# A change to a kernel

A Trainium2 kernel in raw Bass. Each change is traced through the code before it is run; then its result is given, and at the end why.

## The inputs

From the reference program:

~~~python
D_MODEL = 1024
BATCH = 1
SEQ = 512
DEPTH = 1
EPS = 1e-6
CHUNK = 128
SSD_INNER = D_MODEL
SSD_HEADDIM = 64
SSD_HEADS = SSD_INNER // SSD_HEADDIM
SSD_GROUPS = 2
SSD_STATE = 128
SSD_CONV = 4
SSD_CONV_DIM = SSD_INNER + 2 * SSD_GROUPS * SSD_STATE
LRU_WIDTH = D_MODEL
LRU_BLOCKS = 4
LRU_BLOCK = LRU_WIDTH // LRU_BLOCKS
LRU_CONV = 4
LRU_C = 8.0
RET_HEADS = 4
RET_QK_DIM = D_MODEL // (2 * RET_HEADS)
RET_V_DIM = D_MODEL // RET_HEADS
RET_WIDTH = RET_HEADS * RET_V_DIM
ROPE_BASE = 10000.0
FFN_DIM = 3 * D_MODEL
FFN_CONV = 3
N_BRANCHES = 3
IN_SPLITS = (SSD_INNER, SSD_CONV_DIM, SSD_HEADS, LRU_WIDTH, LRU_WIDTH,
             RET_HEADS * RET_QK_DIM, RET_HEADS * RET_QK_DIM, RET_WIDTH, RET_WIDTH,
             N_BRANCHES * D_MODEL)
IN_PROJ_DIM = sum(IN_SPLITS)
DEPTH_2 = 2
N_A_LAYERS = DEPTH_2 // 2
N_B_LAYERS = DEPTH_2 - N_A_LAYERS
D_FF = 2816
FFN_HALF = 0.5
MEM_TOKENS = 256
MEM_HEADS = 4
MEM_HEAD_DIM = 64
MEM_WIDTH = MEM_HEADS * MEM_HEAD_DIM
def setup_inputs(seed=0):
    out = dict(first_inputs(seed))
    for name, value in second_inputs(seed + 1).items():
        if name != "x":
            out[name + "_2"] = value
    return out
def setup_inputs(seed=0):
    import zlib
    import numpy as np
    out = dict(_drawn_inputs(seed))
    spreads = {}
    factors = {'ssd_conv_b': 2.708,
     'ssd_norm': 3.94,
     'lru_b_a': 8.0,
     'lru_b_i': 8.0,
     'norm_ffn': 2.726,
     'ffn_conv_b': 3.8,
     'mem_norm_g_2': 8.0,
     'g_mem_q_2': 8.0,
     'g_mem_k_2': 8.0,
     'g_q_lora_2': 8.0,
     'g_q_nope_2': 8.0,
     'g_q_rope_2': 8.0,
     'kv_norm_g_2': 8.0,
     'g_ckv_2': 8.0,
     'g_k_nope_2': 8.0,
     'g_k_rope_2': 8.0}
    for name, (base, spread) in spreads.items():
        noise = np.random.default_rng([zlib.crc32(name.encode()), seed]).standard_normal(out[name].shape)
        drawn = base * np.exp(spread * noise) if base else spread * noise
        out[name] = __import__('jax').numpy.asarray(drawn.astype(out[name].dtype))
    for name, factor in factors.items():
        out[name] = (out[name] * factor).astype(out[name].dtype)
    return out
~~~

## The kernel

This version passes the check below. Parts that the changes do not touch are left out, as marked.

~~~python
from contextlib import ExitStack
import numpy as np
import concourse.bass as bass
from concourse import mybir
F32 = mybir.dt.float32
F32R = mybir.dt.float32r
I32 = mybir.dt.int32
ALU = mybir.AluOpType
ACT = mybir.ActivationFunctionType
AX = mybir.AxisListType
P = 128
S = 512
D = 1024
DT = D // P
CH = S // P
EPS = 1e-6
KB = 8
RAW, HL = 4, 2
BANKS = 4
AUX = 4
SSD_HEADS, SSD_P, SSD_GROUPS = 16, 64, 2
XBC = 12
LRU_BLOCKS, LRU_C = 4, 8.0
RET_HEADS, RET_DK = 4, 128
F1 = 24
F2 = 22
MEM, MEM_HEADS, MEM_D = 256, 4, 64
MLA_HEADS, QK_DIM = 6, 192
# ... lines 29 to 35 stand in the diff
    ("lru_x", 8, 8, 0), ("gate1", 8, 8, 0), ("lru", 12, 24, 8), ("xbc", 12, 12, 0), ("dt", 1, 1, 0),
    ("br1", 8, 8, 8), ("ssd_y", 8, 16, 8), ("z", 8, 8, 8), ("v", 8, 8, 0), ("br0", 8, 8, 8),
    ("qk", 8, 8, 0), ("g", 8, 8, 0), ("ret_y", 8, 16, 8), ("br2", 8, 8, 8),
# ... lines 39 to 55 left out
ST, PANELS = schedule()
POOL_RUNS = {"first": (3, ST["br0"].n), "retention": (ST["g"].n + 1, ST["br2"].n),
# ... lines 58 to 78 left out
    for rooted, (name, tiles, dim, cols, by_scalar, slots) in enumerate(SMALL_NORMS):
        n = SmallNorm()
        n.tiles, n.dim, n.cols, n.by_scalar, n.heads = tiles, dim, cols, by_scalar, P // dim if dim < P else 1
# ... lines 82 to 84 left out
        first = 8 * (rooted % 8)
# ... lines 86 to 94 left out
    ("mem_norm_g_2", 16), ("g_mem_q_2", 2), ("g_mem_k_2", 2), ("conv_w_2", 18), ("g_q_lora_2", 3),
    ("g_q_nope_2", 1), ("g_q_rope_2", 1), ("kv_norm_g_2", 8), ("g_ckv_2", 2), ("g_k_nope_2", 1), ("g_k_rope_2", 1),
    ("inv_freq", 1),
# ... lines 98 to 104 stand in the diff
    if i is None:
        return buf[:, c]
    return buf[:, bass.ds(i * step + c, 1)].rearrange("p a n -> p (a n)")
def col(vec, c, i, step):
    return vec[:, c:c + 1] if i is None else vec[:, bass.ds(i * step + c, 1)]
class Attention:
    def __init__(self, sems, heads, chunks, u0, t0, width, scale, pairs, probs, p_tok, scores, turned, outs, lag, stat,
# ... lines 112 to 114 left out
        self.heads, self.chunks, self.u0, self.t0, self.width, self.scale = heads, chunks, u0, t0, width, scale
        self.pairs, self.probs, self.p_tok, self.scores, self.turned = pairs, probs, p_tok, scores, turned
        self.outs, self.lag, self.stat, self.cat = outs, lag, stat, cat
        self.per_head = CH // chunks
# ... lines 119 to 129 left out
class Steps:
    def __init__(self, sem):
        self.sem, self.n, self.reg = sem, 0, None
    def up(self, ins):
        ins.then_inc(self.sem, 1)
# ... lines 135 to 142 left out
def build(nc, A, out):
    with ExitStack() as ctx:
        def sb(stack, name, shape, dt=F32):
            return stack.enter_context(nc.sbuf_tensor(name, shape, dt))
        def sem(name):
            return ctx.enter_context(nc.semaphore(name))
# ... lines 149 to 151 left out
        h_hi = sb(ctx, "h_hi", [P, DT, S], F32R)
        h_lo = sb(ctx, "h_lo", [P, DT, S], F32R)
        x = sb(ctx, "x", [P, DT, S])
        stage = sb(ctx, "stage", [P, 2, S])
        tmp = sb(ctx, "tmp", [P, 4, S])
        cpad = sb(ctx, "cpad", [P, 2, S + 4])
        acc = sb(ctx, "acc", [P, S])
        rstd = sb(ctx, "rstd", [P, S])
# ... lines 160 to 166 stand in the diff
            with ExitStack() as r1:
                xb = sb(r1, "xb", [P, DT, S])
                xb_hi = sb(r1, "xb_hi", [P, DT, S], F32R)
# ... lines 170 to 178 stand in the diff
                sgl = sb(r1, "sgl", [P, DT, S])
            with ExitStack() as r1:
                x_in = sb(r1, "x_in", [P, DT, S])
                mg_hi = sb(r1, "mg_hi", [P, DT, S], F32R)
                mg_lo = sb(r1, "mg_lo", [P, DT, S], F32R)
            r1 = one.enter_context(ExitStack())
            sb(r1, "region1", [P, 3 * DT, S])
            with ExitStack() as r2:
                br_hi = sb(r2, "br_hi", [P, DT, S], F32R)
                br_lo = sb(r2, "br_lo", [P, DT, S], F32R)
                with ExitStack() as r3:
                    sg = sb(r3, "sg", [P, DT, S])
                with ExitStack() as r3:
                    scores = sb(r3, "ret_scores", [P, 2, CAUSAL])
# ... lines 193 to 201 stand in the diff
        with ExitStack() as m:
            mid1_hi = sb(m, "mid1_hi", [P, F1, S], F32R)
            mid1_lo = sb(m, "mid1_lo", [P, F1, S], F32R)
# ... lines 205 to 236 left out
                    mem_probs = sb(a, "mem_probs", [P, 2, S])
                    mem_p_tok = sb(a, "mem_p_tok", [P, 2, MEM // P, S])
        ps = ctx.enter_context(nc.psum_tensor("ps", [P, 8, S], F32))
# ... lines 240 to 245 stand in the diff
        mem_k1, mem_v1 = (spare[:, j].rearrange("p (a n) -> p a n", n=MEM) for j in range(2))
        mem_vt1 = rstd[:].rearrange("p (a n) -> p a n", n=MEM)
        cq_hi, cq_lo = h_hi[:, 0:3], h_lo[:, 0:3]
# ... lines 249 to 264 left out
        consts_ready = sem("consts_ready")
# ... lines 266 to 269 left out
        drained = sem("drained")
        posted = sem("posted")
# ... lines 272 to 278 left out
        aux_done = sem("aux_done")
        aux_used = sem("aux_used")
# ... lines 281 to 284 left out
        sp_exp = sem("sp_exp")
        lru_gate = sem("lru_gate")
        lam_ready = sem("lam_ready")
        act_done = sem("act_done")
# ... lines 289 to 294 stand in the diff
        ret_scored = sem("ret_scored")
        ret_masked = sem("ret_masked")
        ret_done = sem("ret_done")
# ... lines 298 to 315 left out
        mem_att = [
            Attention(mem_sems, MEM_HEADS, 2, 0, 0, all_keys, MEM_D ** -0.5, True, probs, p_tok, (ps[:, 5], ps[:, 6]),
                      (ps[:, 7],), (ps[:, 4],), 1, 80, lambda t: (cat_hi[:, CONV_T + t], cat_lo[:, CONV_T + t])),
            Attention(mem_sems, MEM_HEADS, 2, MEM_HEADS * CH // 2, MEM_HEADS // 2, all_keys, MEM_D ** -0.5, True, mem_probs,
# ... lines 320 to 326 left out
        mla_rest = Attention(mla_sems, MLA_HEADS - BESIDE, 1, BESIDE * CH, BESIDE, causal_keys, QK_DIM ** -0.5, False, probs,
# ... lines 328 to 332 left out
        IDENT, ONES = mat["ident"], mat["ones"]
        eps_col = small[:, 160:161]
        whole = [(5, 0), (6, 0), (7, 0), (6, WIDTH[1])]
        def bank(t):
            return ps[:, t % BANKS]
        def vcol(name, c, i=None, step=0):
            return col(vec, VCOL[name] + c, i, step)
# ... lines 340 to 342 left out
        def repeat(eng, name, group, body, steps=None, peel=False, cut=None):
            times = ST[name].tiles // group
            tail = int(ST[name].n + ST[name].panels == PANELS)
# ... lines 346 to 437 left out
        def _(pe):
# ... lines 439 to 452 left out
            def tile_part(n, t, hi, lo, part, parts, ktiles, i=None, nstep=0, tstep=0, ready=None, cols=S, more=None,
                          between=None):
                pe.wait_ge(lo_of(n), at(split_count(n), i, nstep))
                if part == 0:
                    bank_free(t, i, tstep)
                ks = range(part * KB, min(part * KB + KB, ktiles))
                for k in ks:
                    if between and k == between[0]:
                        between[1]()
                    if ready:
                        pe.wait_ge(ready[0], ready[1](k))
                    if more and more[1](k):
                        pe.wait_ge(more[0], more[1](k))
                    mm = three(bank(t)[:, 0:cols], *blocks(n, k - part * KB), hi[:, k], lo[:, k],
                               k == 0, k == ktiles - 1)
                mm.then_inc(panel_done, 1)
            def gemm(name, hi, lo, ready=None, ktiles=KB, groups=None, after_first=None, more=None,
                     between=None):
                st, parts = ST[name], -(-ktiles // KB)
                def body(i, o):
                    first = i is not None or o == 0
                    for b in range(4):
                        for part in range(parts):
                            start = first and b == 0
                            tile_part(st.n + (4 * o + b) * parts + part, st.t + 4 * o + b, hi, lo, part, parts, ktiles,
                                      i, 4 * parts, 4, ready if start else None, more=more if start else None,
                                      between=between if start else None)
                        if after_first and i is None and o == b == 0:
                            after_first()
                if groups is None:
                    repeat(pe, name, 4, body, peel=after_first is not None)
                for o in groups or ():
                    body(None, o)
# ... lines 486 to 501 left out
            def aux_tile():
                if aux[0] >= 4:
                    pe.wait_ge(aux_used, aux[0] - 3)
                if norms[0]:
                    pe.wait_ge(rms_done, norms[0])
                aux[0] += 1
                return ps[:, AUX + (aux[0] - 1) % 4]
# ... lines 509 to 557 left out
            def att_value(a, value, hd):
                tile, first, last = a.tile(hd)
# ... lines 560 to 565 left out
            def att_unit(a, score, value, u):
                pe.wait_ge(a.prob_ready, a.u0 + u + 1)
                if u >= len(a.turned):
                    pe.wait_ge(a.pt_copied, a.u0 + u - len(a.turned) + 1)
# ... lines 570 to 591 left out
            for b in range(LRU_BLOCKS):
# ... lines 593 to 599 left out
                                   k == 0, k == 1)
                mm.then_inc(panel_done, 1)
                for j in range(2):
# ... lines 603 to 661 stand in the diff
            gemm("v", h_hi, h_lo, groups=[1])
            gemm("br0", br_hi, br_lo, (h_ready, h_tile))
            gemm("qk", h_hi, h_lo)
            for j in range(DT):
                tile_part(ST["g"].n + j, ST["g"].t + j, h_hi, h_lo, 0, 1, KB)
                dst = aux_tile()
                pe.wait_ge(drained, ST["qk"].t + j + 1)
                nc.tensor.matmul(dst, mat["pair_turn"], qk[:, j], start=True, stop=True).then_inc(aux_done, 1)
                dst = aux_tile()
                pe.wait_ge(drained, ST["v"].t + j + 1)
                for c in range(CH):
                    mm = nc.tensor.transpose(dst[:, P * c:P * c + P], sgl[:, j, P * c:P * c + P], IDENT)
                mm.then_inc(aux_done, 1)
            st = ST["ret_y"]
            pe.wait_ge(aux_used, aux[0])
# ... lines 677 to 685 left out
            for hd in range(RET_HEADS):
# ... lines 687 to 689 left out
                for j in range(2):
# ... lines 691 to 693 left out
                    for c in range(CH):
                        mm = nc.tensor.matmul(bank(t)[:, P * c:S], v_tok[:, c, f:f + P],
                                              scores[:, hd % 2, OFF[c]:OFF[c] + WIDTH[c]], start=c == 0, stop=True,
                                              skip_group_check=c > 0)
# ... lines 698 to 709 left out
            def half(hd):
# ... lines 711 to 805 left out
            def turn(tile):
                nc.tensor.matmul(aux_tile(), mat["half_turn"], tile, start=True, stop=True).then_inc(aux_done, 1)
# ... lines 808 to 831 left out
            pe.wait_ge(drained, ST["wo1"].t)
# ... lines 833 to 835 left out
            for j in range(MLA_HEADS // 2):
                normalised("qr2" if j == 2 else "qr1")
                turn(q_rope[:, j])
            def mla_score(dst, unit):
                hd, lc = unit // CH, unit % CH
# ... lines 841 to 847 stand in the diff
                    mm = nc.tensor.matmul(dst[:, P * c:S], v_mla[:, c, P * hd:P * hd + P], p_tok[:, hd % 2, c, P * c:S],
                                          start=c == 0, stop=True, skip_group_check=c > 0)
                return mm
# ... lines 851 to 869 left out
        def _(act):
            norms, aux = [0], [0]
            def split(n, i=None, step=0):
                if n >= PANELS:
                    return
                r = n % RAW
                act.wait_ge(w_loaded[r], at(16 * (n // RAW + 1), i, 4 * step))
                if n >= HL:
                    act.wait_ge(panel_done, at(n - HL + 1, i, step))
                nc.scalar.activation(w_hi[:, n % HL], raw[:, r], ACT.Copy).then_inc(hi_ready, 1)
            def drain(n, t, dst, i=None, step=0, tstep=0, func=ACT.Copy, rows=slice(0, P), cols=S, bias=0.0):
                act.wait_ge(panel_done, at(n + 1, i, step))
                nc.scalar.activation(dst, bank(t)[rows, 0:cols], func, bias=bias).then_inc(drained, 1)
# ... lines 883 to 886 left out
            def gemm(name, dst, func=ACT.Copy, parts=1, groups=None):
                st = ST[name]
                def body(i, o):
                    for b in range(4):
                        for part in range(parts):
                            n = st.n + (4 * o + b) * parts + part
                            split(n + 1, i, 4 * parts)
                        drain(n, st.t + 4 * o + b, dst(4 * o + b, i), i, 4 * parts, 4, func)
                if groups is None:
                    repeat(act, name, 4, body)
                for o in groups or ():
                    body(None, o)
# ... lines 899 to 933 left out
            def att_unit(a, u):
# ... lines 935 to 938 left out
                for e in range(a.chunks):
                    ins = nc.scalar.activation(a.prob(u)[:, w * e:w * e + w], a.scores[u % a.ahead][:, w * e:w * e + w],
# ... lines 941 to 966 left out
            for b in range(LRU_BLOCKS):
                n, t = st.n + 3 * b, st.t + 6 * b
                split(n + 1)
                for m in range(2):
                    if b:
                        act.wait_ge(posted, st.s + 2 * b - 1 + m)
                    for g, name in enumerate(("lru_b_a", "lru_b_i")):
                        drain(n, t + 2 * m + g, tmp[:, m + 2 * g], func=ACT.Sigmoid, bias=vcol(name, 2 * b + m))
                    act.wait_ge(drained, t + 2 * m + 1)
# ... lines 976 to 978 left out
                for m in range(2):
                    act.wait_ge(lru_gate, 4 * b + m + 1)
                    nc.scalar.activation(spare[:, m], tmp[:, m], ACT.Sqrt).then_inc(lru_gate, 1)
                for j in range(2):
                    if j:
                        split(n + 3)
                    drain(n + 1 + j, t + 4 + j, stage_slot(st.s + 2 * b + j), func=ACT.Gelu_apprx_tanh)
            st = ST["xbc"]
            pad_of = to_pad("xbc")
            def silu(c, i=None):
                act.wait_ge(conv_done, at(CV["xbc"] + c + 1, i, 4))
                tile = pick(xbc, c, i, 4)
                nc.scalar.activation(tile, tile, ACT.Silu).then_inc(act_done, 1)
            def xbc_body(i, o):
                for b in range(4):
                    c = 4 * o + b
                    split(st.n + c + 1, i, 4)
                    drain(st.n + c, st.t + c, pad_of(c, i), i, 4, 4)
                    if c >= 2:
                        silu(c - 2, i)
            repeat(act, "xbc", 4, xbc_body, peel=True)
            n, t = ST["dt"].n, ST["dt"].t
# ... lines 1001 to 1031 stand in the diff
            act.wait_ge(drained, st.t + st.tiles)
            for o in range(2):
                half = sg[:, 4 * o:4 * o + 4]
                if o == 0:
                    nc.scalar.activation(half, half, ACT.Sigmoid).then_inc(gate0_ready, 1)
# ... lines 1037 to 1039 left out
                if o == 1:
                    nc.scalar.activation(half, half, ACT.Sigmoid).then_inc(gate0_ready, 1)
# ... lines 1042 to 1044 left out
            for j in range(DT):
                split(st.n + j + 1)
                aux[0] += 2
                act.wait_ge(aux_done, aux[0])
                drain(st.n + j, st.t + j, sgl[:, j], func=ACT.Silu)
            st = ST["ret_y"]
            for hd in range(RET_HEADS):
                split(st.n + 2 * hd + 1)
                for j in range(2):
# ... lines 1054 to 1056 left out
                    nc.scalar.activation(dst, bank(t), ACT.Copy).then_inc(drained, 1)
                for j in range(2):
                    k = 2 * hd + j
                    drain(st.n + k, st.t + 4 * hd + 2 + j, qk[:, hd + 4 * j], func=ACT.Sigmoid)
# ... lines 1061 to 1199 left out
        def _(dve):
# ... lines 1201 to 1203 left out
            def done(ins):
                steps.up(ins)
                dve.wait_ge(dve_step, steps.value())
            def split(n, i=None, step=0):
                if n >= PANELS or split_by_pool(n):
                    return
                dve.wait_ge(hi_ready, at(n + 1, i, step))
                v.tensor_tensor(w_lo[:, n % HL], raw[:, n % RAW], w_hi[:, n % HL].bitcast(F32), ALU.subtract)\
                    .then_inc(lo_ready, 1)
            def halves(hi, lo, src, sem=None):
                done(v.tensor_copy(hi, src))
                ins = v.tensor_tensor(lo, src, hi.bitcast(F32), ALU.subtract)
                if sem is None:
                    done(ins)
                else:
                    ins.then_inc(sem, 1)
            def drained_tile(t, i=None, step=0):
                dve.wait_ge(drained, at(t + 1, i, step))
# ... lines 1222 to 1235 left out
            def gemm(name, post, nsteps, parts=1, groups=None, before=None):
                st = ST[name]
                def body(i, o):
                    for b in range(4):
                        for part in range(parts):
                            split(st.n + (4 * o + b) * parts + part + 1, i, 4 * parts)
                        if post:
                            drained_tile(st.t + 4 * o + b, i, 4)
                            post(4 * o + b, i)
                        if before:
                            before(4 * o + b)
                if groups is None:
                    repeat(dve, name, 4, body, (steps, 4 * nsteps))
                for o in groups or ():
                    body(None, o)
# ... lines 1251 to 1290 left out
            def log1p_twice(n, z, w):
                done(v.tensor_scalar(z, n, 2.0, None, ALU.add))
                done(v.reciprocal(z, z))
                done(v.scalar_tensor_tensor(out=z, in0=n, scalar=2.0, in1=z, op0=ALU.mult, op1=ALU.mult))
                done(v.tensor_tensor(w, z, z, ALU.mult))
                coef = [1.0 / ((2 * k + 1) * 4.0 ** k) for k in range(9)]
                done(v.tensor_scalar(n, w, coef[8], None, ALU.mult))
                for k in range(7, 0, -1):
                    done(v.scalar_tensor_tensor(out=n, in0=n, scalar=coef[k], in1=w, op0=ALU.add, op1=ALU.mult))
                done(v.scalar_tensor_tensor(out=n, in0=n, scalar=1.0, in1=z, op0=ALU.add, op1=ALU.mult))
# ... lines 1301 to 1303 left out
            def aux_tile():
                aux[0] += 1
                dve.wait_ge(aux_done, aux[0])
                return ps[:, AUX + (aux[0] - 1) % 4]
# ... lines 1308 to 1317 left out
            def small_norm(name, tiles, gains):
                r = aux_tile()[:, 0:NORM[name].cols]
                for tile, gain in zip(tiles, gains):
                    ins = v.scalar_tensor_tensor(out=tile, in0=tile, scalar=gain, in1=r, op0=ALU.mult, op1=ALU.mult)
# ... lines 1322 to 1331 left out
            def att_out(a, tile):
                dve.wait_ge(a.pv_done, a.t0 + tile + 1)
                hi, lo = a.cat(tile)
                halves(hi, lo, a.outs[tile % len(a.outs)], a.pv_taken)
            def att_unit(a, u):
# ... lines 1337 to 1341 left out
                for e in range(a.chunks):
                    prob = a.prob(u)[:, w * e:w * e + w]
                    ins = v.tensor_scalar(prob, prob, small[:, a.columns(u, 2, e)], None, ALU.mult)
                ins.then_inc(a.prob_ready, 1)
                if u + a.ahead - 1 < a.n:
                    att_max(a, u + a.ahead - 1)
                for hd in a.due(u, 1):
                    tile, _, last = a.tile(hd)
                    if last:
                        att_out(a, tile)
            def residual(scale, name, gain, base=None, to=(h_hi, h_lo), old=None):
                st = ST[name]
                def post(c, i):
                    src = stage[:, (st.s + c) % 2]
# ... lines 1356 to 1360 left out
                    ins = v.scalar_tensor_tensor(out=xt, in0=src, scalar=scale, in1=xt if base is None else base[:, c],
                                                 op0=ALU.mult, op1=ALU.add)
                    if gain is None:
                        ins.then_inc(posted, 1)
# ... lines 1365 to 1373 left out
            for k in range(DT):
                dve.wait_ge(x_loaded[k], 16)
                times_gain(u_hi[:, k], u_lo[:, k], x[:, k], vcol("norm_mix", k), u_ready)
            split(1)
# ... lines 1378 to 1385 stand in the diff
            split(2)
            reciprocal_root()
            st = ST["lru_x"]
            drained_to = [acc[:], cpad[:, 0, 4:], cpad[:, 1, 4:], stage[:, 0], stage[:, 1]]
            def lru_in(c):
                src, dst = drained_to[c % 5], xb[:, c]
# ... lines 1392 to 1408 left out
            dve.wait_ge(sp_exp, 2)
            log1p_twice(neg, z, w)
            done(v.scalar_tensor_tensor(out=neg, in0=lam, scalar=0.0, in1=neg, op0=ALU.max, op1=ALU.add))
            v.tensor_scalar(small[:, 0:8], neg, LRU_C / 2, None, ALU.mult).then_inc(lam_ready, 1)
# ... lines 1413 to 1415 left out
            for b in range(LRU_BLOCKS):
# ... lines 1417 to 1419 left out
                for m in range(2):
# ... lines 1421 to 1431 left out
                    drained_tile(t + 4 + m)
# ... lines 1433 to 1436 left out
            def ssd_in(c, i):
                convolve(pick(xbc, c, i, 4), cpad[:, (CV["xbc"] + c) % 2], 4,
                         lambda k, c, i, s: vcol("ssd_conv_w", XBC * k + c, i, s),
# ... lines 1440 to 1491 stand in the diff
                done(v.tensor_tensor(y, y, stage[:, (ST["z"].s + c) % 2], ALU.mult))
                square_sum(y, posted)
            def next_branch(name, split_out=False, gate=lambda c, i: pick(sg, c, i, 4)):
                def post(c, i):
                    part, m = tmp[:, 2 + c % 2], pick(x, c, i, 4)
                    done(v.tensor_tensor(part, gate(c, i), stage[:, (ST[name].s + c) % 2], ALU.mult))
                    ins = v.tensor_tensor(m, m, part, ALU.add)
# ... lines 1499 to 1501 left out
                    else:
                        ins.then_inc(posted, 1)
# ... lines 1504 to 1513 left out
            for j in range(DT):
                split(ST["g"].n + j + 1)
                turned = aux_tile()
                scale = 1.0 if j < RET_HEADS else RET_DK ** -0.5
# ... lines 1518 to 1520 left out
                v.tensor_tensor(q, q, turned, ALU.add).then_inc(aux_used, 1)
                src = aux_tile()
                v.tensor_copy(v_tok[:, :, P * j:P * j + P], src.rearrange("p (c n) -> p c n", n=P)).then_inc(aux_used, 1)
            st = ST["ret_y"]
            def mask(hd):
# ... lines 1526 to 1528 left out
                for c in range(CH):
                    b, o = whole[c]
                    ins = v.tensor_tensor(scores[:, hd % 2, OFF[c]:OFF[c] + WIDTH[c]], ps[:, b, o:o + WIDTH[c]],
# ... lines 1532 to 1826 left out
def weight_stream(I):
# ... lines 1828 to 1835 left out
    lru = []
    for b in range(LRU_BLOCKS):
        lru.append(blocks_of([blk(m[0, b], k, c) for c in range(2) for m in (I["lru_w_a"], I["lru_w_i"]) for k in range(2)]))
# ... lines 1839 to 1869 left out
def tables():
    f = np.float32
    r, c = np.meshgrid(np.arange(P), np.arange(P), indexing="ij")
    turn = np.zeros((P, P), f)
    turn[np.arange(1, P, 2), np.arange(0, P, 2)] = -1
    turn[np.arange(0, P, 2), np.arange(1, P, 2)] = 1
    half = np.zeros((P, P), f)
# ... lines 1877 to 1883 stand in the diff
    ang = (np.arange(S, dtype=f)[:, None] * inv[None]).astype(f).astype(np.float64)
    rope = np.stack([np.repeat(np.cos(ang).T, 2, 0), np.repeat(np.sin(ang).T, 2, 0)], 1).astype(f)
    gamma = np.log(1.0 - np.exp2(-5.0 - np.arange(RET_HEADS)))
# ... lines 1887 to 1889 left out
    return np.ascontiguousarray(np.stack(mats, 1)), rope, ret, np.tile(freq, 4)
def kernel(**inputs):
# ... lines 1892 to 1894 left out
    mats, rope, ret, freq = tables()
# ... lines 1896 to 1914 left out
~~~

## The check

Each version is built for the chip and then run in the instruction-level simulator with its race detector on. The run must end, and the outputs must be finite and agree with the reference within bounds. A version can fail by a data race, a semaphore race, a deadlock, NaN or inf, wrong values, a read of memory that it has not written, or a refusal by the build. The simulator fills memory that was never written with NaN and refuses most reads of bytes that still belong to an earlier tile.

## Change 1, to the kernel above

~~~diff
--- before.py
+++ after.py
@@ -29,7 +29,6 @@
 CONV_T = 6
 NEG = -1e30
 WIDTH = [S - P * c for c in range(CH)]
-BANK_CHUNKS = [(5, (0,)), (6, (1, 3)), (7, (2,))]
 OFF = [0, WIDTH[0], WIDTH[0] + WIDTH[1] + WIDTH[3], WIDTH[0] + WIDTH[1]]
 CAUSAL = sum(WIDTH)
 STAGES = [
@@ -98,7 +97,7 @@
 ]
 VCOL = {name: sum(n for _, n in VECS[:i]) for i, (name, _) in enumerate(VECS)}
 NVEC = sum(n for _, n in VECS)
-MATS = ["ident", "ones", "neg_upper", "neg_lower", "pair_turn", "half_turn", "ones64"]
+MATS = ["ident", "ones", "upper", "neg_lower", "pair_turn", "half_turn", "ones64"]
 def at(c, i, step):
     return c if i is None else i * step + c
 def pick(buf, c, i, step):
@@ -160,7 +159,7 @@
         vec = sb(ctx, "vec", [P, NVEC])
         mats = sb(ctx, "mats", [P, len(MATS), P])
         ident_r = sb(ctx, "ident_r", [P, P], F32R)
-        neg_r = sb(ctx, "neg_r", [P, 2, P], F32R)
+        neg_r = sb(ctx, "neg_r", [P, P], F32R)
         small = sb(ctx, "small", [P, 164])
         mat = {name: mats[:, j] for j, name in enumerate(MATS)}
         with ExitStack() as one:
@@ -170,9 +169,12 @@
                 xb_lo = sb(r1, "xb_lo", [P, DT, S], F32R)
             with ExitStack() as r1:
                 xbc = sb(r1, "xbc", [P, XBC, S])
-                cb = sb(r1, "cb", [P, SSD_GROUPS, CAUSAL])
-                decay = sb(r1, "decay", [P, 2, CAUSAL])
+                cb = sb(r1, "cb", [P, SSD_GROUPS, S])
+                decay = sb(r1, "decay", [P, 4, S])
                 dt_rows = sb(r1, "dt_rows", [SSD_HEADS, 2, S])
+                grown = sb(r1, "grown", [P, 2, S])
+                b_tok = sb(r1, "b_tok", [P, SSD_GROUPS, CH - 1, P])
+                tok = sb(r1, "tok", [P, 4, CH * SSD_HEADS])
             with ExitStack() as r1:
                 qk = sb(r1, "qk", [P, DT, S])
                 v_tok = sb(r1, "v_tok", [P, CH, D])
@@ -193,9 +195,9 @@
                     rope_r = sb(r3, "rope_r", [P, 2, S])
             with ExitStack() as r2:
                 xs_tok = sb(r2, "xs_tok", [P, CH, D])
-                acs = sb(r2, "acs", [SSD_HEADS, CAUSAL])
-                acs_hi = sb(r2, "acs_hi", [SSD_HEADS, CAUSAL], F32R)
-                acs_lo = sb(r2, "acs_lo", [SSD_HEADS, CAUSAL], F32R)
+                xw_tok = sb(r2, "xw_tok", [P, CH - 1, D])
+                acs_hi = sb(r2, "acs_hi", [SSD_HEADS, S], F32R)
+                acs_lo = sb(r2, "acs_lo", [SSD_HEADS, S], F32R)
             r2 = one.enter_context(ExitStack())
             sb(r2, "region2", [P, 3 * DT, S])
             spare = sb(one, "spare", [P, 2, S])
@@ -240,6 +242,9 @@
         mem1_squares = [buf[:, j, MEM * e:MEM * e + MEM]
                         for buf in (stage, cpad[:, :, 4:]) for j in range(2) for e in range(2)]
         u_hi, u_lo = br_hi, br_lo
+        acs = acc[0:SSD_HEADS]
+        dt_tok, neg_acs, tail, whole_chunk = (tok[:, k] for k in range(4))
+        states = [[tmp[:, 0], tmp[:, 1]], [tmp[:, 2], tmp[:, 3]], [spare[:, 0], spare[:, 1]]]
         x_squares = [tmp[:, k] for k in range(4)] + [stage[:, k] for k in range(2)] + [acc[:], spare[:, 0]]
         by_token = lambda ap: ap.rearrange("p a (b n) -> p (a b) n", n=MEM)
         mem1_hi, mem1_lo = by_token(h_hi[:, 4:8]), by_token(h_lo[:, 4:8])
@@ -289,6 +294,13 @@
         gate0_ready = sem("gate0_ready")
         acs_ready = sem("acs_ready")
         bcast_done = sem("bcast_done")
+        tail_in = sem("tail_in")
+        tail_done = sem("tail_done")
+        grown_done = sem("grown_done")
+        weighed = sem("weighed")
+        state_done = sem("state_done")
+        state_taken = sem("state_taken")
+        carried = sem("carried")
         decay_done = sem("decay_done")
         m_ready = sem("m_ready")
         y_done = sem("y_done")
@@ -603,59 +615,106 @@
                     tile_part(n + 1 + j, t + 4 + j, h_hi, h_lo, 0, 1, KB)
             gemm("xbc", h_hi, h_lo)
             tile_part(ST["dt"].n, ST["dt"].t, h_hi, h_lo, 0, 1, KB)
-            gemm("br1", br_hi, br_lo, (posted, lambda k: ST["lru"].s + k + 1))
+            def br1_tiles(first, last):
+                st = ST["br1"]
+                for j in range(first, last):
+                    tile_part(st.n + j, st.t + j, br_hi, br_lo, 0, 1, KB,
+                              ready=(posted, lambda k: ST["lru"].s + k + 1) if j == 0 else None)
+            br1_tiles(0, 2)
             pe.wait_ge(act_done, XBC)
             for g in range(SSD_GROUPS):
-                for cs in ((0,), (1, 3), (2,)):
-                    dst, o = aux_tile(), 0
-                    for c in cs:
-                        mm = nc.tensor.matmul(dst[:, o:o + WIDTH[c]], xbc[:, 8 + g, P * c:P * c + P],
-                                              xbc[:, 10 + g, P * c:S], start=True, stop=True)
-                        o += WIDTH[c]
-                    mm.then_inc(aux_done, 1)
-            for j in range(DT):
                 dst = aux_tile()
                 for c in range(CH):
-                    mm = nc.tensor.transpose(dst[:, P * c:P * c + P], xbc[:, j, P * c:P * c + P], IDENT)
+                    mm = nc.tensor.matmul(dst[:, P * c:P * c + P], xbc[:, 8 + g, P * c:P * c + P],
+                                          xbc[:, 10 + g, P * c:P * c + P], start=True, stop=True)
                 mm.then_inc(aux_done, 1)
+            for g in range(SSD_GROUPS):
+                dst = aux_tile()
+                for c in range(CH - 1):
+                    mm = nc.tensor.transpose(dst[:, P * c:P * c + P], xbc[:, 8 + g, P * c:P * c + P], IDENT)
+                mm.then_inc(aux_done, 1)
+            br1_tiles(2, 4)
             pe.wait_ge(acs_ready, 1)
             dst = aux_tile()
             for c in range(CH):
                 nc.tensor.transpose(dst[:, 16 * c:16 * c + 16], dt_rows[:, 0, P * c:P * c + P], IDENT[0:16, 0:16])
-                mm = nc.tensor.transpose(dst[:, 64 + 16 * c:80 + 16 * c], acs[:, OFF[c]:OFF[c] + P], IDENT[0:16, 0:16])
+                mm = nc.tensor.transpose(dst[:, 64 + 16 * c:80 + 16 * c], acs[:, P * c:P * c + P], IDENT[0:16, 0:16])
             mm.then_inc(aux_done, 1)
+            turned = aux[0]
+            br1_tiles(4, 6)
+            pe.wait_ge(aux_used, turned)
+            nc.tensor.matmul(aux_tile()[:, 0:64], IDENT[:, P - 1:P].to_broadcast([P, P]), neg_acs, start=True, stop=True)\
+                .then_inc(aux_done, 1)
+            br1_tiles(6, 8)
             st = ST["ssd_y"]
+            def y_tile(p):
+                return st.t + (2 + 2 * p if p < DT - 2 else DT + p)
+            def gate_tile(j):
+                tile_part(st.n + j, st.t + (j if j < 2 else 2 * j - 1), h_hi, h_lo, 0, 1, KB)
+            def xs_turned(first, last):
+                for j in range(first, last):
+                    dst = aux_tile()
+                    for c in range(CH):
+                        mm = nc.tensor.transpose(dst[:, P * c:P * c + P], xbc[:, j, P * c:P * c + P], IDENT)
+                    mm.then_inc(aux_done, 1)
+            xs_turned(0, 4)
+            gate_tile(0)
+            xs_turned(4, 8)
+            gate_tile(1)
             pe.wait_ge(aux_used, aux[0])
+            pe.wait_ge(acs_ready, 2)
             def spread(hd):
+                if hd >= 2:
+                    pe.wait_ge(grown_done, hd - 1)
                 sel = ident_r[0:16, hd:hd + 1].to_broadcast([16, P])
-                for j, (b, cs) in enumerate(BANK_CHUNKS):
-                    if hd:
-                        pe.wait_ge(decay_done, 3 * hd - 2 + j)
-                    lo, hi = OFF[cs[0]], OFF[cs[-1]] + WIDTH[cs[-1]]
-                    dst = ps[:, b, 0:hi - lo]
-                    nc.tensor.matmul(dst, sel, acs_hi[:, lo:hi], start=True, stop=False)
-                    nc.tensor.matmul(dst, sel, acs_lo[:, lo:hi], start=False, stop=True)
-                    for c in cs:
-                        o = OFF[c] - lo
-                        mm = nc.tensor.matmul(dst[:, o:o + P], ident_r[:], neg_r[:, 0], start=False, stop=True,
-                                              skip_group_check=True)
-                mm.then_inc(bcast_done, 1)
-            spread(0)
-            for hd in range(SSD_HEADS):
-                if hd + 1 < SSD_HEADS:
-                    spread(hd + 1)
-                p = hd // 2
-                t, rows = st.t + 2 * p, slice(SSD_P * (hd % 2), SSD_P * (hd % 2) + SSD_P)
+                dst = ps[:, 4 + hd % 2]
+                nc.tensor.matmul(dst, sel, acs_hi[:], start=True, stop=False)
+                nc.tensor.matmul(dst, sel, acs_lo[:], start=False, stop=True).then_inc(bcast_done, 1)
+            def y_diag(hd):
+                t, rows, feats = y_tile(hd // 2), slice(SSD_P * (hd % 2), SSD_P * (hd % 2) + SSD_P), slice(SSD_P * hd, SSD_P * hd + SSD_P)
                 if hd % 2 == 0:
                     bank_free(t)
-                else:
-                    tile_part(st.n + p, t + 1, h_hi, h_lo, 0, 1, KB)
                 pe.wait_ge(m_ready, hd + 1)
                 for c in range(CH):
-                    mm = nc.tensor.matmul(bank(t)[rows, P * c:S], xs_tok[:, c, SSD_P * hd:SSD_P * hd + SSD_P],
-                                          decay[:, hd % 2, OFF[c]:OFF[c] + WIDTH[c]], start=c == 0, stop=True,
-                                          skip_group_check=c > 0)
+                    mm = nc.tensor.matmul(bank(t)[rows, P * c:P * c + P], xs_tok[:, c, feats],
+                                          decay[:, hd % 4, P * c:P * c + P], start=True, stop=True)
                 mm.then_inc(y_done, 1)
+            def chunk_state(g, c, b):
+                k = (CH - 1) * g + c
+                pe.wait_ge(weighed, g + 1)
+                if k >= 2:
+                    pe.wait_ge(state_taken, k - 1 if g == 0 else k)
+                nc.tensor.matmul(ps[:, b], b_tok[:, g, c], xw_tok[:, c, S * g:S * g + S], start=True, stop=True)\
+                    .then_inc(state_done, 1)
+            def y_carried(p):
+                g = p // 4
+                pe.wait_ge(state_taken, (CH - 1) * (g + 1))
+                if p:
+                    pe.wait_ge(posted, st.s + p)
+                for c in range(1, CH):
+                    mm = nc.tensor.matmul(ps[:, 6, P * c:P * c + P], states[c - 1][g][:, P * (p % 4):P * (p % 4) + P],
+                                          xbc[:, 10 + g, P * c:P * c + P], start=True, stop=True)
+                mm.then_inc(carried, 1)
+            spread(0)
+            spread(1)
+            chunk_state(0, 0, 6)
+            chunk_state(0, 1, 7)
+            for p in range(DT):
+                if p + 1 < DT:
+                    spread(2 * p + 2)
+                y_diag(2 * p)
+                if p == 0:
+                    chunk_state(0, 2, 6)
+                if p + 2 < DT:
+                    gate_tile(p + 2)
+                if p + 1 < DT:
+                    spread(2 * p + 3)
+                y_diag(2 * p + 1)
+                if 1 <= p <= 3:
+                    chunk_state(1, p - 1, 7)
+                if p:
+                    y_carried(p - 1)
+            y_carried(DT - 1)
             gemm("z", h_hi, h_lo, groups=(0, 1))
             gemm("v", h_hi, h_lo, groups=[0])
             norm_sum(posted, ST["z"].s + 8)
@@ -841,7 +900,7 @@
                 w, q = P * (lc + 1), slice(P * lc, P * lc + P)
                 nc.tensor.matmul(dst[:, 0:w], q_nope[:, hd, q], k_nope[:, hd, 0:w], start=True, stop=False)
                 nc.tensor.matmul(dst[:, 0:w], q_rope[half(hd), hd // 2, q], krope[half(hd), 0, 0:w], start=False, stop=True)
-                return nc.tensor.matmul(dst[:, w - P:w], ident_r[:], neg_r[:, 1], start=False, stop=True,
+                return nc.tensor.matmul(dst[:, w - P:w], ident_r[:], neg_r[:], start=False, stop=True,
                                         skip_group_check=True)
             def mla_value(dst, hd):
                 for c in range(CH):
@@ -1001,31 +1060,42 @@
             split(n + 1)
             silu(XBC - 2)
             silu(XBC - 1)
-            drain(n, t, decay[0:16, 0, 0:S], func=ACT.Identity, rows=slice(0, 16), bias=vcol("ssd_dt_bias", 0)[0:16])
+            drain(n, t, decay[0:16, 0], func=ACT.Identity, rows=slice(0, 16), bias=vcol("ssd_dt_bias", 0)[0:16])
             act.wait_ge(sp_in, 2)
-            nc.scalar.activation(decay[0:16, 0, S:2 * S], decay[0:16, 0, S:2 * S], ACT.Exp).then_inc(sp_exp, 1)
+            nc.scalar.activation(decay[0:16, 1], decay[0:16, 1], ACT.Exp).then_inc(sp_exp, 1)
             gemm("br1", to_stage("br1"))
             st = ST["ssd_y"]
-            aux[0] += 6 + DT + 1
-            act.wait_ge(aux_used, aux[0])
+            aux[0] += 4 + 2 + DT
+            split(st.n + 1)
+            act.wait_ge(tail_in, 1)
+            nc.scalar.activation(tok[:, 2:4], tok[:, 2:4], ACT.Exp).then_inc(tail_done, 1)
+            act.wait_ge(posted, ST["br1"].s + DT)
+            def gate_out(j):
+                drain(st.n + j, st.t + (j if j < 2 else 2 * j - 1), sg[:, j])
             def pair_out(p):
                 dst = stage_slot(st.s + p)
                 act.wait_ge(y_done, 2 * p + 2)
-                nc.scalar.activation(dst, bank(st.t + 2 * p), ACT.Copy).then_inc(drained, 1)
-                drain(st.n + p, st.t + 2 * p + 1, sg[:, p])
+                nc.scalar.activation(dst, bank(st.t + (2 + 2 * p if p < DT - 2 else DT + p)), ACT.Copy).then_inc(drained, 1)
+                if p + 2 < DT:
+                    gate_out(p + 2)
+            gate_out(0)
+            split(st.n + 2)
+            gate_out(1)
             for hd in range(SSD_HEADS):
                 act.wait_ge(bcast_done, hd + 1)
-                if hd >= 2:
-                    act.wait_ge(y_done, hd - 1)
-                for b, cs in BANK_CHUNKS:
-                    for c in cs:
-                        o = OFF[c] - OFF[cs[0]]
-                        ins = nc.scalar.activation(decay[:, hd % 2, OFF[c]:OFF[c] + WIDTH[c]], ps[:, b, o:o + WIDTH[c]],
-                                                   ACT.Exp, bias=small[:, 80 + 16 * c + hd:81 + 16 * c + hd])
-                    ins.then_inc(decay_done, 1)
-                if hd % 2:
-                    split(st.n + hd // 2 + 1)
-                elif hd:
+                if hd >= 4:
+                    act.wait_ge(y_done, hd - 3)
+                for c in range(CH):
+                    ins = nc.scalar.activation(decay[:, hd % 4, P * c:P * c + P], ps[:, 4 + hd % 2, P * c:P * c + P], ACT.Exp,
+                                               bias=neg_acs[:, 16 * c + hd:16 * c + hd + 1])
+                ins.then_inc(decay_done, 1)
+                p, rows = hd // 2, slice(SSD_P * (hd % 2), SSD_P * (hd % 2) + SSD_P)
+                if p >= 2:
+                    act.wait_ge(posted, st.s + p - 1)
+                nc.scalar.activation(grown[rows, p % 2, P:S], ps[rows, 4 + hd % 2, P:S], ACT.Exp).then_inc(grown_done, 1)
+                if hd % 2 and hd // 2 < DT - 2:
+                    split(st.n + hd // 2 + 3)
+                elif hd % 2 == 0 and hd:
                     pair_out(hd // 2 - 1)
             pair_out(SSD_HEADS // 2 - 1)
             gemm("z", to_stage("z"), ACT.Silu)
@@ -1378,8 +1448,7 @@
             dve.wait_ge(ones_loaded, 16)
             dve.wait_ge(const_loaded, 32)
             v.tensor_copy(ident_r[:], mat["ident"])
-            v.tensor_copy(neg_r[:, 0], mat["neg_upper"])
-            v.tensor_copy(neg_r[:, 1], mat["neg_lower"]).then_inc(consts_ready, 1)
+            v.tensor_copy(neg_r[:], mat["neg_lower"]).then_inc(consts_ready, 1)
             lam, neg, z, w = (small[:, o:o + 8] for o in (16, 24, 32, 40))
             done(v.tensor_scalar(lam, vec[:, VCOL["lru_lambda"]:VCOL["lru_lambda"] + 8], -1.0, None, ALU.mult))
             minus_abs(neg, lam)
@@ -1440,52 +1509,100 @@
                          lambda c, i, s: vcol("ssd_conv_b", c, i, s), c, i, 4, conv_done, 1)
             gemm("xbc", ssd_in, 3)
             split(ST["dt"].n + 1)
-            raw_dt, neg = decay[0:16, 0, 0:S], decay[0:16, 0, S:2 * S]
+            raw_dt, neg = decay[0:16, 0], decay[0:16, 1]
             drained_tile(ST["dt"].t)
             minus_abs(neg, raw_dt)
             dve.wait_ge(sp_exp, 3)
-            log1p_twice(neg, decay[0:16, 1, 0:S], decay[0:16, 1, S:2 * S])
+            log1p_twice(neg, decay[0:16, 2], decay[0:16, 3])
             done(v.scalar_tensor_tensor(out=dt_rows[:, 0], in0=raw_dt, scalar=0.0, in1=neg, op0=ALU.max, op1=ALU.add))
             done(v.tensor_scalar(dt_rows[:, 1], dt_rows[:, 0], small[0:16, 9:10], None, ALU.mult))
-            def first_branch(c, i):
-                v.tensor_tensor(pick(x, c, i, 4), pick(sg, c, i, 4), stage[:, (ST["br1"].s + c) % 2], ALU.mult)\
-                    .then_inc(posted, 1)
-            gemm("br1", first_branch, 0)
+            for c in range(CH):
+                ins = v.tensor_tensor_scan(acs[:, P * c:P * c + P], ONES[0:16, 0:1].to_broadcast([16, P]),
+                                           dt_rows[:, 1, P * c:P * c + P], 0.0, ALU.mult, ALU.add)
+            ins.then_inc(acs_ready, 1)
+            def br1_tiles(first, last):
+                st = ST["br1"]
+                for c in range(first, last):
+                    split(st.n + c + 1)
+                    drained_tile(st.t + c)
+                    v.tensor_tensor(x[:, c], sg[:, c], stage[:, (st.s + c) % 2], ALU.mult).then_inc(posted, 1)
+            def per_head(cols):
+                return cols.unsqueeze(2).to_broadcast([P, cols.shape[1], SSD_P])
+            by_head = lambda ap: ap.rearrange("p (h n) -> p h n", n=SSD_P)
+            br1_tiles(0, 3)
             for g in range(SSD_GROUPS):
-                for cs in ((0,), (1, 3), (2,)):
-                    src, o = aux_tile(), 0
-                    for c in cs:
-                        ins = v.tensor_copy(cb[:, g, OFF[c]:OFF[c] + WIDTH[c]], src[:, o:o + WIDTH[c]])
-                        o += WIDTH[c]
-                    ins.then_inc(aux_used, 1)
-            for c in range(CH):
-                rows = slice(OFF[c], OFF[c] + WIDTH[c])
-                done(v.tensor_tensor_scan(acs[:, rows], ONES[0:16, 0:1].to_broadcast([16, WIDTH[c]]),
-                                          dt_rows[:, 1, P * c:S], 0.0, ALU.mult, ALU.add))
-            halves(acs_hi[:], acs_lo[:], acs[:], acs_ready)
+                src = aux_tile()
+                v.tensor_tensor(cb[:, g].rearrange("p (c n) -> p c n", n=P), src.rearrange("p (c n) -> p c n", n=P),
+                                mat["upper"].unsqueeze(1).to_broadcast([P, CH, P]), ALU.mult).then_inc(aux_used, 1)
+            for g in range(SSD_GROUPS):
+                src = aux_tile()
+                v.tensor_copy(b_tok[:, g], src[:, 0:(CH - 1) * P].rearrange("p (c n) -> p c n", n=P)).then_inc(aux_used, 1)
+            src = aux_tile()
+            done(v.tensor_copy(dt_tok, src[:, 0:64]))
+            v.tensor_scalar(neg_acs, src[:, 64:128], -1.0, None, ALU.mult).then_inc(aux_used, 1)
+            br1_tiles(3, 6)
+            src = aux_tile()
+            dve.wait_ge(aux_used, aux[0] - 1)
+            done(v.tensor_scalar(whole_chunk, src[:, 0:64], -1.0, None, ALU.mult))
+            ins = v.tensor_tensor(tail, whole_chunk, neg_acs, ALU.add)
+            ins.then_inc(tail_in, 1)
+            dve.wait_ge(tail_in, 1)
+            v.memset(small[:, 144:145], 0.0).then_inc(aux_used, 1)
+            br1_tiles(6, 8)
+            st = ST["ssd_y"]
             for j in range(DT):
                 src = aux_tile()
-                v.tensor_copy(xs_tok[:, :, P * j:P * j + P], src.rearrange("p (c n) -> p c n", n=P)).then_inc(aux_used, 1)
-            src = aux_tile()
-            done(v.tensor_copy(small[:, 16:80], src[:, 0:64]))
-            v.tensor_scalar(small[:, 80:144], src[:, 64:128], -1.0, None, ALU.mult).then_inc(aux_used, 1)
-            st = ST["ssd_y"]
+                for c in range(CH):
+                    ins = v.tensor_tensor(by_head(xs_tok[:, c, P * j:P * j + P]), by_head(src[:, P * c:P * c + P]),
+                                          per_head(dt_tok[:, 16 * c + 2 * j:16 * c + 2 * j + 2]), ALU.mult)
+                ins.then_inc(aux_used, 1)
+                if j == 0:
+                    halves(acs_hi[:], acs_lo[:], acs[:], acs_ready)
+            def weigh(g):
+                if g == 0:
+                    dve.wait_ge(aux_used, aux[0])
+                    dve.wait_ge(tail_done, 1)
+                for c in range(CH - 1):
+                    ins = v.tensor_tensor(by_head(xw_tok[:, c, S * g:S * g + S]), by_head(xs_tok[:, c, S * g:S * g + S]),
+                                          per_head(tail[:, 16 * c + 8 * g:16 * c + 8 * g + 8]), ALU.mult)
+                ins.then_inc(weighed, 1)
+            def carry(g, c, b):
+                dve.wait_ge(state_done, (CH - 1) * g + c + 1)
+                if c == 0:
+                    v.tensor_copy(states[0][g], ps[:, b]).then_inc(state_taken, 1)
+                    return
+                dve.wait_ge(state_taken, (CH - 1) * g + c)
+                done(v.tensor_tensor(by_head(states[c][g]), by_head(states[c - 1][g]),
+                                     per_head(whole_chunk[:, 16 * c + 8 * g:16 * c + 8 * g + 8]), ALU.mult))
+                v.tensor_tensor(states[c][g], states[c][g], ps[:, b], ALU.add).then_inc(state_taken, 1)
             def pair_in(p):
-                drained_tile(st.t + 2 * p)
-                v.scalar_tensor_tensor(out=xbc[:, p], in0=xbc[:, p], scalar=vcol("ssd_d", p), in1=stage[:, (st.s + p) % 2],
-                                       op0=ALU.mult, op1=ALU.add).then_inc(posted, 1)
-            for hd in range(SSD_HEADS):
-                dve.wait_ge(decay_done, 3 * hd + 3)
-                g = hd * SSD_GROUPS // SSD_HEADS
-                for c in range(CH):
-                    rows = slice(OFF[c], OFF[c] + WIDTH[c])
-                    ins = v.scalar_tensor_tensor(out=decay[:, hd % 2, rows], in0=decay[:, hd % 2, rows],
-                                                 scalar=small[:, 16 + 16 * c + hd:17 + 16 * c + hd], in1=cb[:, g, rows],
-                                                 op0=ALU.mult, op1=ALU.mult)
-                ins.then_inc(m_ready, 1)
-                if hd and hd % 2 == 0:
-                    pair_in(hd // 2 - 1)
-            pair_in(SSD_HEADS // 2 - 1)
+                y, late = xbc[:, p], grown[:, p % 2, P:S]
+                dve.wait_ge(carried, p + 1)
+                dve.wait_ge(grown_done, 2 * p + 2)
+                done(v.tensor_tensor(late, late, ps[:, 6, P:S], ALU.mult))
+                drained_tile(st.t + (2 + 2 * p if p < DT - 2 else DT + p))
+                done(v.scalar_tensor_tensor(out=y, in0=y, scalar=vcol("ssd_d", p), in1=stage[:, (st.s + p) % 2],
+                                            op0=ALU.mult, op1=ALU.add))
+                v.tensor_tensor(y[:, P:S], y[:, P:S], late, ALU.add).then_inc(posted, 1)
+            def masked(hd):
+                dve.wait_ge(decay_done, hd + 1)
+                v.scalar_tensor_tensor(out=decay[:, hd % 4], in0=decay[:, hd % 4], scalar=3e38,
+                                       in1=cb[:, hd * SSD_GROUPS // SSD_HEADS], op0=ALU.min, op1=ALU.mult).then_inc(m_ready, 1)
+            weigh(0)
+            masked(0)
+            carry(0, 0, 6)
+            carry(0, 1, 7)
+            masked(1)
+            carry(0, 2, 6)
+            weigh(1)
+            for hd in range(2, SSD_HEADS):
+                masked(hd)
+                if hd % 2 == 0 and hd >= 4:
+                    if hd <= 8:
+                        carry(1, hd // 2 - 2, 7)
+                    pair_in(hd // 2 - 2)
+            pair_in(DT - 2)
+            pair_in(DT - 1)
             clear_acc()
             def gate_z(c, i):
                 y = pick(xbc, c, i, 4)
@@ -1877,7 +1994,7 @@
     for o in (0, 64):
         half[o + 32 + np.arange(32), o + np.arange(32)] = -1
         half[o + np.arange(32), o + 32 + np.arange(32)] = 1
-    mats = [np.eye(P, dtype=f), np.ones((P, P), f), np.where(r > c, f(NEG), f(0)), np.where(c > r, f(NEG), f(0)), turn, half,
+    mats = [np.eye(P, dtype=f), np.ones((P, P), f), (r <= c).astype(f), np.where(c > r, f(NEG), f(0)), turn, half,
             (r // 64 == c // 64).astype(f)]
     lin = np.arange(64, dtype=f) * (f(1) / f(63))
     inv = (f(1) / (f(10000.0) ** lin)).astype(f)
~~~

### Trace

**Step 1. Hunks in order.**
- `BANK_CHUNKS` goes. `MATS` swaps "neg_upper" for "upper". `neg_r` becomes [P,P].
- Region 1: `cb` 2S, `decay` 4 slots, new `grown`, `b_tok`, `tok`. Region 2: `xw_tok` 6S, `acs_hi`/`acs_lo` S each. `acs` becomes `acc[0:16]`; `states` lie on `tmp` and `spare`.
- Seven new semaphores.
- PE: br1 in pieces, aux tiles reordered, chunked SSD on banks 4/5 (spread), 6/7 (state), 6 (carried), new tile numbering.
- PE MLA: `neg_r[:]`.
- ACT: `tail_in`/`tail_done`, `decay_done` once per head, `grown`, `gate_out`.
- DVE: scans per chunk, `weigh`, `carry`, `masked`, `pair_in`.
- `tables`: `(r <= c)`.

**Step 2. Space.** Region 1 in units of S: 12+2+4+2+2+1.5+0.5 = 24, exactly `3 * DT`. Region 2: 8+6+1+1 = 16 of 24, so `sg` at 16..24 is untouched. It fits.

**Step 3. Does `xs_tok`/`xw_tok`/`acs_hi` overwrite `br_hi`/`br_lo` while br1 reads them?** DVE writes `xs_tok` only after `br1_tiles(6, 8)`, whose `drained_tile(st.t + 7)` follows the last br1 matmul. `halves(acs_hi...)` comes at j=0, later still. Closed. The early cumulative sum sits in `acc`, outside that region. `clear_acc()` comes after all pairs.

**Step 4. Aux count.** PE: 2+2+1+1+8 = 14. DVE consumes 2+2+1+1+8. ACT adds `4 + 2 + DT` = 14. Tile 5 (bank 4) waits `aux_used` 2, tile 6 (bank 5) waits 5 through `turned`, tile 10 waits 6, which the memset of `small[:, 144:145]` raises after `whole_chunk` was read with `done`. Agreed.

**Step 5. br1 interleave, deadlock?** PE tile 2 follows aux 1..4, which have no slot wait. DVE `br1_tiles(0, 3)` needs PE tile 2 only. PE tile 5's aux waits `acs_ready` 1, raised by DVE before br1. DVE waits `aux_done` 5, then tiles 3..5; PE `br1_tiles(4, 6)` needs `drained` of tiles 0 and 1. DVE waits aux 6, which PE issues before br1 tile 6. ACT's drain of tile 7 needs posted tile 5. No cycle.

**Step 6. `tok` hazards.** `whole_chunk` is done, `tail` raises `tail_in`; ACT exponentiates `tok[:, 2:4]` after `tail_in` 1; DVE reads them after `tail_done` 1. `neg_acs` as ACT bias is covered by the same wait. `IDENT[:, P - 1:P]` broadcast as lhsT picks row 127, hence each chunk's total. Correct.

**Step 7. Tile numbers.** Gates: 0,1,3,5,7,9,11,13. y: 2,4,6,8,10,12,14,15. Each once. ACT drains gate0, gate1, then y(p), gate(p+2), matching `drained` as a count. PE opens y(p) at 2p+2 (the last, y(7), at 15) and gate(p+2) at 2p+3. Panel p+2's `split` runs at odd head 2p-1: head 1 gives n+3, head 11 gives n+8, and n+1, n+2 are explicit. `split(n+2)` needs gate 0 finished, and it stands after `gate_out(0)`. Who makes the low halves in this range is left out; no DVE split existed for ssd_y before either.

**Step 8. Banks 4/5.** `spread(hd)` waits `grown_done` hd-1, so head hd-2's last read is over; ACT is strict FIFO, so its decay reads precede. ACT rewrites `decay[hd % 4]` after `y_done` hd-3, i.e. head hd-4 consumed. Heads 0 and 1 follow aux 13 and 14, covered by `aux_used` 14. Closed.

**Step 9. Banks 6/7.** k=0 to 6, k=1 to 7, k=2 to 6 after `state_taken` 1. k=3 to 7 after 3, k=4 after 4, k=5 after 5. `y_carried(0)` on 6 waits `state_taken` 3, which is k=2's read. `y_carried(p)` waits posted st.s+p; `pair_in(p-1)` read bank 6 under `done` before posting. No collision is found.

**Step 10. Main loop cycle?** Head 4: ACT raises `decay_done` 5, then waits posted st.s+1. DVE does masked(4), carry(1,0) (PE end of p=1, needing `grown_done` 4 and `m_ready` 4), pair_in(0) (carried 1, y0 drained by ACT at head 2). It posts. Head 14: ACT waits posted st.s+6 from pair_in(5), needing carried 6 at PE's end of p=6, whose `spread(13)` needs `grown_done` 12 and whose `y_diag(13)` needs `m_ready` 14. Available. End: pair_out(7) needs posted st.s+6, already given; pair_in(6) needs carried 7, pair_in(7) carried 8. It ends.

**Step 11. Arithmetic.** `cb` is B·C with s on partitions, masked s<=l. Chunk state is b_tok^T·(dt·x·exp(total-acs_s)), [state, 512 features]. `carry` multiplies by exp(total) of chunk c and adds. `y_carried` uses states[c-1] for chunk c and `grown` = exp(acs_l). `dt` is folded into `xs_tok` for heads 2j, 2j+1. D term uses undisturbed `xbc[:, p]`. This matches the recurrence.

**Step 12. Overflow?** For s>l, exp(acs_l-acs_s) is positive in the exponent and may be inf over 128 steps. `masked` does min with 3e38, then times a zero of `cb`: 0. No NaN follows, but an intermediate inf could exist if the checker refuses those; the check text requires outputs finite. This stays open as a risk.

**Step 13. Same-engine reads.** `cb` and `xs_tok` are covered by `dve.wait_ge(aux_used, aux[0])`; state reads by `state_taken` waits; `late` by `done`. The scans' results reach `halves` through PE's aux 5. The start=True groups in `y_diag` close at once on disjoint columns, and `has_written` clearing leaves data (the Trainium skill, "PSUM — Partial Sum Buffer"). Operands: one PSUM input per DVE instruction, and quadrants match.

**Step 14. Later reuse.** `sgl[0:4]` covers decay slots 2,3 and `dt_rows`; ACT writes it after `y_done` 16. `tmp` and `spare` are free after `carried` 8. Uses of `tmp`, `spare` and `acc` in the left-out convolution cannot be seen; ACT's dt drain follows `conv_done` 20, which orders `acc`.

**Step 15. Weighing.** No certain fault was found. The riskiest new access is `y_carried` on bank 6, closed by `pe.wait_ge(posted, st.s + p)`; the remaining doubt is the intermediate inf. The forecast is that the version passes.

Verdict before the run: it passes the check (chance of passing: 77 in 100).

### Result

The version produced NaN or inf.

~~~text
NonfiniteError: dt.float32@ps_set+2304:[[4096, 128], [1, 128]]_acted has 407 nonfinite elements, 2.484130859375%
~~~

## Trying a fix

Step 12 found this: offset 2304 is bank 4, column 256, so an even head's chunk 2 in ACT's `decay` exponential; its 407 infinities precede `masked`'s `min`. The exponent must be capped at zero before `ACT.Exp`, without altering the bank `grown` also reads.

~~~diff
--- before.py
+++ after.py
@@ -1087,7 +1087,9 @@
                     act.wait_ge(y_done, hd - 3)
                 for c in range(CH):
-                    ins = nc.scalar.activation(decay[:, hd % 4, P * c:P * c + P], ps[:, 4 + hd % 2, P * c:P * c + P], ACT.Exp,
-                                               bias=neg_acs[:, 16 * c + hd:16 * c + hd + 1])
+                    ins = nc.scalar.activation(decay[:, hd % 4, P * c:P * c + P], ps[:, 4 + hd % 2, P * c:P * c + P], ACT.Relu,
+                                               bias=small[:, 80 + 16 * c + hd:81 + 16 * c + hd], scale=-1.0)
                 ins.then_inc(decay_done, 1)
+                act.wait_ge(decay_done, 2 * hd + 1)
+                nc.scalar.activation(decay[:, hd % 4], decay[:, hd % 4], ACT.Exp, scale=-1.0).then_inc(decay_done, 1)
                 p, rows = hd // 2, slice(SSD_P * (hd % 2), SSD_P * (hd % 2) + SSD_P)
                 if p >= 2:
@@ -1540,4 +1542,5 @@
             src = aux_tile()
             done(v.tensor_copy(dt_tok, src[:, 0:64]))
+            done(v.tensor_copy(small[:, 80:144], src[:, 64:128]))
             v.tensor_scalar(neg_acs, src[:, 64:128], -1.0, None, ALU.mult).then_inc(aux_used, 1)
             br1_tiles(3, 6)
@@ -1586,5 +1589,5 @@
                 v.tensor_tensor(y[:, P:S], y[:, P:S], late, ALU.add).then_inc(posted, 1)
             def masked(hd):
-                dve.wait_ge(decay_done, hd + 1)
+                dve.wait_ge(decay_done, 2 * hd + 2)
                 v.scalar_tensor_tensor(out=decay[:, hd % 4], in0=decay[:, hd % 4], scalar=3e38,
                                        in1=cb[:, hd * SSD_GROUPS // SSD_HEADS], op0=ALU.min, op1=ALU.mult).then_inc(m_ready, 1)
~~~

`Relu` of acs_s - acs_l, then `Exp` of its negative, gives at most 1 everywhere and the same value where s <= l. The positive sums sit in `small[:, 80:144]`, which the earlier kernel used here, and `tail_in` orders them. `decay_done` now rises twice per head, and `masked` counts that. Left-out uses of `small` or a second fault hidden until now remain the risk, a moderate one. Chance of passing: 80 in 100.

The patched version passed the check.

The run confirms that capping the exponent removes the non-finite result and that the doubled `decay_done` count works; it was not run on a chip. The patch removes the infinities where they arose and keeps the chunked change, at the price of one more ACT pass per head, a wait on it and one DVE copy; where the min and the zero already repair the value, it leaves the result as it was. The `scalar=3e38` with `ALU.min` in `masked` now bounds nothing and could go. The choice of columns in `small` was not tested apart. The sums copied there are the ones not negated, rather than positive ones: they fall along each chunk and are zero or less. That they fall, on which "the same value where s <= l" rests, depends on `small[0:16, 9:10]`, whose lines are left out.

## Why change 1 failed

The deciding rule, that an activation's own output must be finite even where a later zero discards it, comes from the message. Before the change, `neg_r[:, 0]` added −1e30 to the unwanted entries in PSUM ahead of the Exp, so they came out as zero. On a chip (not run) the code clips inf to 3e38 and multiplies by 0, giving 0, so likely only the checker objects.

The trace in hindsight. Step 12 left its finding as a risk because outputs alone were taken to be checked. The check's own list of failures names "NaN or inf" without limiting it to the outputs, so an intermediate was not excluded. The removed `neg_upper` matmul showed that the Exp had lost its guard, and the new `scalar=3e38` with `ALU.min` suggests that inf was expected. The step worked out no bound on the exponent.

Two smaller errors. Step 4 says the fifth aux tile waits `aux_used` 2; `aux[0] - 3` with `aux[0]` = 4 gives 1. Step 10 puts `spread(13)` in the trip p = 6; that trip issues `spread(14)` and `spread(15)`, the latter needing `grown_done` 14, which head 13 supplies. Neither changes its conclusion.

To carry over. When a mask moves from before an Exp to after it, bound the exponent on the masked side; a later min and zero may repair the value, yet this checker rejects the inf in the activation's own result.
